# A change to a kernel

A Trainium2 kernel in raw Bass. Each change is traced through the code before it is run; then its result is given, and at the end why.

## The inputs

From the reference program:

~~~python
D_MODEL = 1024
BATCH = 1
SEQ = 1024
DEPTH = 2
DEC_BATCH = 1
DEC_SEQ = 64
PAST_LEN = 256
CHUNK = 64
Q_BLOCK = 128
N_EVEN = (DEPTH + 1) // 2
N_ODD = DEPTH // 2
HEAD_DIM = 64
H_A = 4
DK_A = HEAD_DIM
DV_A = 2 * HEAD_DIM
H_B = 8
DK_B = HEAD_DIM
H_C = D_MODEL // HEAD_DIM
C_PAST_CHUNKS = 8
C_BAND_PAST = C_PAST_CHUNKS * CHUNK
REL_CLIP = 256
D_FF = 4 * D_MODEL
NORM_EPS = 1e-6
A_QK = H_A * 2 * DK_A
A_V = H_A * DV_A
B_QK = H_B * DK_B
D_IN_EVEN = 2 * A_QK + A_V + 3 * B_QK + H_B
D_MIX = A_V + B_QK
NEG_INF = -1e30
kernel_name = 'hybrid_streaming_encoder_step'
_drawn_inputs = setup_inputs
def setup_inputs(seed: int = 0) -> dict:
    key = jax.random.key(seed)
    ks = jax.random.split(key, 32)
    def nrm(k, shape, scale=1.0):
        return scale * jax.random.normal(k, shape, jnp.float32)
    w_c = min(C_BAND_PAST, PAST_LEN)
    return {
        'x_prompt': nrm(ks[0], (BATCH, SEQ, D_MODEL)),
        'x_sample': nrm(ks[1], (DEC_BATCH, DEC_SEQ, D_MODEL)),
        'cache_a_k': nrm(ks[2], (N_EVEN, DEC_BATCH, PAST_LEN, H_A, 2 * DK_A)),
        'cache_a_v': nrm(ks[3], (N_EVEN, DEC_BATCH, PAST_LEN, H_A, DV_A)),
        'cache_b_k': nrm(ks[4], (N_EVEN, DEC_BATCH, PAST_LEN, H_B, DK_B)),
        'cache_b_v': nrm(ks[5], (N_EVEN, DEC_BATCH, PAST_LEN, H_B, DK_B)),
        'cache_b_logf': jax.nn.log_sigmoid(2.0 + nrm(ks[6], (N_EVEN, DEC_BATCH, PAST_LEN, H_B), 0.5)),
        'cache_c_k': nrm(ks[7], (N_ODD, DEC_BATCH, w_c, H_C, HEAD_DIM)),
        'cache_c_v': nrm(ks[8], (N_ODD, DEC_BATCH, w_c, H_C, HEAD_DIM)),
        'w_in_even': nrm(ks[9], (N_EVEN, D_MODEL, D_IN_EVEN), D_MODEL ** -0.5),
        'b_forget': 2.0 + nrm(ks[10], (N_EVEN, H_B), 0.1),
        'lam_q1': nrm(ks[11], (N_EVEN, DK_A), 0.1),
        'lam_k1': nrm(ks[12], (N_EVEN, DK_A), 0.1),
        'lam_q2': nrm(ks[13], (N_EVEN, DK_A), 0.1),
        'lam_k2': nrm(ks[14], (N_EVEN, DK_A), 0.1),
        'subln_g': 1.0 + nrm(ks[15], (N_EVEN, DV_A), 0.05),
        'w_out_even': nrm(ks[16], (N_EVEN, D_MIX, D_MODEL), D_MIX ** -0.5),
        'w_in_odd': nrm(ks[17], (N_ODD, D_MODEL, 3 * D_MODEL), D_MODEL ** -0.5),
        'rel_bias': nrm(ks[18], (N_ODD, H_C, 2 * REL_CLIP + 1), 0.5),
        'w_out_odd': nrm(ks[19], (N_ODD, D_MODEL, D_MODEL), D_MODEL ** -0.5),
        'g_pre_mix': 1.0 + nrm(ks[20], (DEPTH, D_MODEL), 0.05),
        'g_post_mix': 1.0 + nrm(ks[21], (DEPTH, D_MODEL), 0.05),
        'g_pre_ffn': 1.0 + nrm(ks[22], (DEPTH, D_MODEL), 0.05),
        'g_post_ffn': 1.0 + nrm(ks[23], (DEPTH, D_MODEL), 0.05),
        'w_ffn_up': nrm(ks[24], (DEPTH, D_MODEL, D_FF), D_MODEL ** -0.5),
        'w_ffn_down': nrm(ks[25], (DEPTH, D_FF, D_MODEL), D_FF ** -0.5),
    }
def setup_inputs(seed=0):
    import zlib
    import numpy as np
    out = dict(_drawn_inputs(seed))
    spreads = {}
    factors = {}
    for name, (base, spread) in spreads.items():
        noise = np.random.default_rng([zlib.crc32(name.encode()), seed]).standard_normal(out[name].shape)
        drawn = base * np.exp(spread * noise) if base else spread * noise
        out[name] = __import__('jax').numpy.asarray(drawn.astype(out[name].dtype))
    for name, factor in factors.items():
        out[name] = (out[name] * factor).astype(out[name].dtype)
    return out
~~~

## The kernel

This version passes the check below. Parts that the changes do not touch are left out, as marked.

~~~python
import concourse.bass as bass
from concourse import mybir
from contextlib import ExitStack, contextmanager
P = 128
D_MODEL, D_FF = 1024, 4096
KT_D = D_MODEL // P
N_PROMPT, N_SAMPLE, N_CACHE = 1024, 64, 256
TOK = N_PROMPT + N_SAMPLE
CHUNKS = [(0, 384), (384, 384), (768, 320)]
GROUPS = 8
FF_GROUPS = 8
KCOLS = N_PROMPT + N_CACHE + N_SAMPLE
# ... lines 13 to 73 left out
def stage_loads(units):
    return {f"ld{s}": 16 * sum(STAGE[u] == s for u in units) for s in range(3)}
def add(*counts):
    out = {}
    for c in counts:
        for name, v in c.items():
            out[name] = out.get(name, 0) + v
    return out
FROM_ONE = ("S", "ttr", "T", "tA", "tD", "pv", "oe", "oa", "ot", "ost")
def make_sections():
    out = []
    triple, quad = stage_loads(range(3)), stage_loads(range(4))
    def attention(layer, kind, g0, reps, proj):
        per = dict(qkhi=2, qklo=2, S=18, ttr=18, ex=18, ri=9, T=10, tA=10, pv=9, oe=9,
                   bias=16 if kind == "A" else 32, vc=16, kst=16, vst=16, evD=9 * proj)
        if kind == "A":
            per.update(tD=1, cs=9, comb=9, ms=9, rs=9, on2=9, ot=9, oa=9)
        else:
            per.update(tD=10, sc=18)
        if kind == "C":
            per.update(cm=1)
        if proj:
            per = add(per, dict(D=9, whi=3, wlo=3, kc=16, ost=16), triple)
        else:
            per = add(per, dict(D=8, evA=8, whi=9, wlo=9, os0=16, os1=16, os2=16, os3=16, ohi=21, olo=21, o7h=3, o7l=3),
                      stage_loads([3]), quad, quad)
        out.append(Section("ATT", layer, reps, per, units=3 if proj else 8, att=kind, g0=g0, proj=proj))
    for layer in (0, 1):
        n = 4 if layer == 0 else 3
        out.append(Section("T0", layer, 1, add(dict(D=3 * n, evD=9, whi=3, wlo=3, kc=16), triple), units=n))
        if layer == 0:
            attention(0, "A", 0, 1, True)
            attention(0, "A", 1, 3, True)
            attention(0, "B", 4, 3, True)
            attention(0, "B", 7, 1, False)
        else:
            attention(1, "C", 8, 1, True)
            attention(1, "C", 9, 6, True)
            attention(1, "C", 15, 1, False)
        out.append(Section("OUT", layer, 1, add(dict(D=16, evA=16, whi=8, wlo=8), quad, quad), units=8))
        for f, reps in ((0, 1), (1, FF_GROUPS - 2), (FF_GROUPS - 1, 1)):
            last = f == FF_GROUPS - 1
            nxt = 4 if not last else 3 if layer == 0 else 0
            per = add(dict(D=36, evD=36, uhi=12, um=12, uu=12, whi=4 + nxt, wlo=4 + nxt), quad, stage_loads(range(nxt)))
            out.append(Section("FF", layer, reps, per, units=8, f=f, last=last, nxt=nxt))
    base, unit, loaded = add(dict(whi=4, wlo=4), quad, {name: 1 for name in FROM_ONE}), 0, 4
    for s in out:
        s.base, s.unit, s.loaded = dict(base), unit, loaded
        unit += s.reps * s.units
        loaded += s.reps * s.per["wlo"]
        base = add(base, {name: v * s.reps for name, v in s.per.items()})
    assert base["wlo"] == unit == loaded
    return out, base, unit
SECTIONS, TOTALS, UNITS = make_sections()
def section(kind, layer, last=False):
    return next(s for s in SECTIONS if s.kind == kind and s.layer == layer and (not last or s.last))
NORMS = {0: dict(pre=("pre_mix", 0)), 1: dict(post=("post_mix", 0), pre=("pre_ffn", 0)),
         2: dict(post=("post_ffn", 0), pre=("pre_mix", 1)), 3: dict(post=("post_mix", 1), pre=("pre_ffn", 1)),
         4: dict(post=("post_ffn", 1))}
JOBS = [(n, c, part) for n in range(5)
        for c, part in (((0, "post"), (0, "pre"), (1, "post"), (2, "post"), (1, "pre"), (2, "pre")) if n % 2 else
                        ((0, "post"), (1, "post"), (0, "pre"), (2, "post"), (1, "pre"), (2, "pre"))) if part in NORMS[n]]
GAINS = [(which, layer) for which in ("pre_mix", "post_mix", "pre_ffn", "post_ffn") for layer in (0, 1)]
def nth_of(n, c, part):
    return [j for j in JOBS if j[2] == part].index((n, c, part))
AFTER_OUT = {
    "act": dict(post_rq=(-7.3, 1.3, 5.5), pre_hi0=(-5.75, 2.75, 7.4), pre_sq0=(-5.25, 3.25, 7.9), pre_hi1=(-4.8, 3.7, 8.4),
                pre_sq1=(-4.3, 4.2, 8.9), pre_rq=(-0.3, 7.5, 11.3)),
    "dve": dict(post_st=(-6.9, 1.5, 6.0), post_x0=(-6.75, 2.0, 6.4), post_x1=(-5.75, 2.75, 7.4), pre_lo0=(-4.75, 3.75, 8.4),
                pre_lo1=(-4.7, 4.95, 8.5), pre_red0=(-3.6, 6.05, 9.2), pre_red1=(-3.25, 6.1, 9.25), pre_st=(-0.05, 7.95, 11.8)),
    "pe": dict(post_stat=(-7.75, 0.75, 5.5), pre_stat=(-0.5, 7.5, 11.25)),
    "pool": dict(post_store=(-4.9, 3.6, 8)),
}
AFTER_FF = {
    "act": dict(post_rq=(1.05, 6.05, 10.9), pre_hi0=(2.5, 6.9, 12.5), pre_sq0=(2.9, 6.95, 12.9), pre_hi1=(3.5, 8.1, 13.5),
                pre_sq1=(3.9, 8.5, 13.9), pre_rq=(7.95, 12.6, 14.95)),
    "dve": dict(post_st=(2.05, 6.6), post_x0=(2.5, 6.9), post_x1=(3.5, 7.9), pre_lo0=(4.5,), pre_lo1=(4.6,),
                pre_red0=(6.2,), pre_red1=(6.25,), pre_st=(8.3,)),
    "pe": dict(post_stat=(0.75, 6, 10.25), pre_stat=(7.75, 11.75, 14.6)),
    "pool": dict(post_load=(0, 4, 8), post_store=(3.95, 8.5, 14)),
# ... lines 154 to 162 stand in the diff
    plan = AT_END if n == 4 else AFTER_OUT if n % 2 else AFTER_FF
    at = [(t, c, what) for what, ticks in plan[engine].items() for c, t in enumerate(ticks)]
    return [(c, what) for t, c, what in sorted(at) if start <= t < end]
SQUARES = {1: 2 * KT_D, 2: 3 * KT_D, 3: 2 * KT_D, 4: 3 * KT_D}
def squares_at(n, t=0):
    return sum(SQUARES[k] for k in range(1, n)) + t
def square_of(n, t):
    if n % 2:
        return 1 + t % 8 // 4, t in (0, 4)
    return t // KT_D, t % KT_D == 0
NORM_ON = 9
NORM_ON_FF = 5
OUT_TICK = 11
def build_program(nc, x_in, w_in, gains_in, subg_in, bf_in, lam_in, kcache, vcache, logf_cache, alibi, rel_bias,
                  ident_in, below_in, above_in, y_out, k_out, v_out, logf_out, vband_out):
    f32, f32r, bf16 = mybir.dt.float32, mybir.dt.float32r, mybir.dt.bfloat16
    ALU, ACT, AX = mybir.AluOpType, mybir.ActivationFunctionType, mybir.AxisListType
    ctx = ExitStack()
    with ctx:
        spot = [-(-nc.sbuf_base // 32) * 32]
        def place(name, offset, shape, dt=f32, size=4):
            for n in shape[1:]:
                size *= n
            assert offset + size <= nc.sbuf_usable_end, (name, offset, size)
            return nc.alloc_sbuf_tensor_at(name, shape, dt, offset=offset), offset + -(-size // 32) * 32
        def own(name, shape, dt=f32, size=4):
            t, spot[0] = place(name, spot[0], shape, dt, size)
            return t
        XH, XL = own("XH", [P, 8 * TOK], f32r), own("XL", [P, 8 * TOK], f32r)
        WH = [own(f"WH{s}", [P, 8 * P], f32r) for s in range(4)]
        WL = [own(f"WL{s}", [P, 8 * P], f32r) for s in range(4)]
        WS = [own(f"WS{s}", [P, 8 * P]) for s in range(3)]
        ident, mean = own("ident", [P, P]), own("mean", [P, P])
        below, above = own("below", [P, 192], bf16, 2), own("above", [P, 192], bf16, 2)
        G = own("G", [P, 8 * KT_D])
        RB = own("RB", [P, TOK])
        subg, bF, nlam = own("subg", [P, 1]), own("bF", [8, 1]), own("nlam", [P, 1])
        halfpow, eps = own("halfpow", [P, 1]), own("eps", [P, 1])
        NM, L, RI = (own(n, [P, 8]) for n in ("NM", "L", "RI"))
        stats = own("stats", [P, 14])
        CS, MS, RSO = (stats[:, 4 * n:4 * n + 4] for n in range(3))
        hold = stats[:, 12:13]
        r, xb = spot[0], 8 * TOK * 4
        assert r % 64 == 0
        XRES, _ = place("XRES", r, [P, 8 * TOK])
        U, _ = place("U", r, [P, 8 * TOK], f32r)
        ACC, z = place("ACC", r + xb, [P, 8 * TOK])
        QT, z1 = place("QT", z, [P, TOK])
        KT, z1 = place("KT", z1, [P, KCOLS])
        VT, z1 = place("VT", z1, [P, TOK])
        TU, z2 = place("TU", z, [P, 2, 384])
        TS, _ = place("TS", z2, [P, 2, 384])
        SQ, z1 = place("SQ", z1, [P, 2, 384])
        OC0, _ = place("OC0", z, [P, KT_D * CHUNKS[0][1]])
        PSO = RB
        PSX, z1 = place("PSX", z1, [P, 384])
        ZZH, z1 = place("ZZH", z1, [P, 2, 384])
        Qh, a = place("Qh", r, [P, QCOLS], f32r)
        Ql, a = place("Ql", a, [P, QCOLS], f32r)
        Kh, a = place("Kh", a, [P, KCOLS], f32r)
        Kl, a = place("Kl", a, [P, KCOLS], f32r)
        V, a = place("V", a, [P, 11, P])
        BIAS, a = place("BIAS", a, [P, 2, KCOLS])
        f0 = a
        PR, a = place("PR", a, [P, 2, 2, N_PROMPT])
        PT, a = place("PT", a, [P, 2, 8, P])
        OT, a = place("OT", a, [P, TOK])
        ON, a = place("ON", a, [P, 4, P])
        assert a <= z
        ZF, _ = place("ZF", f0, [8, KCOLS])
        FA, _ = place("FA", f0 + KCOLS * 4, [8, KCOLS])
        LF, f1 = place("LF", f0 + 4 * N_PROMPT * 4, [8, KCOLS])
        assert f0 + 2 * KCOLS * 4 <= r + xb + 8 * CHUNKS[0][1] * 4 and f1 <= f0 + (4 * N_PROMPT + 2 * 8 * P) * 4
        ZZ, f1 = place("ZZ", f0 + (4 * N_PROMPT + 2 * 8 * P) * 4, [8, KCOLS])
        LQ, f1 = place("LQ", f1, [P, 4, 64])
        LP, f1 = place("LP", f1, [P, 2])
        assert a <= f1 <= z
        NC, _ = place("NC", f0 - KCOLS * 4, [8, KCOLS])
        RB0, _ = place("RB0", z + (TOK + KCOLS + 384) * 4, [16, 513])
        RB1, _ = place("RB1", z + (2 * TOK + KCOLS) * 4, [16, 768])
# ... lines 243 to 258 left out
        sem = {n: semaphore(n) for n in names}
        sem.update({n: semaphore(n) for n in (
            "x0q hq lq wha wla fin x0h xi0 xi1 xi2 evG zz sq0 red xl0 xl1 xl2 xst0 xst1 xst2 "
            "sqo sum sqx tr ps sta zr zs nu rf gn ym ya yst xs xu hh hl").split()})
# ... lines 263 to 274 left out
        def ct(buf, c, k, n=1):
            o, w = CHUNKS[c]
            return buf[:, 8 * o + k * w:8 * o + (k + n) * w]
# ... lines 278 to 280 left out
        def norms_over(eng, first_attention):
            n = 0 if first_attention.layer == 0 else 2
            for name, each in (("hl", 2), ("ps", 1)):
                wait(eng, name, each * (nth_of(n, 2, "pre") + 1))
# ... lines 285 to 304 left out
        def _(sp):
# ... lines 306 to 330 left out
            for sec in SECTIONS:
# ... lines 332 to 343 left out
                elif sec.kind == "ATT":
# ... lines 345 to 347 left out
                    def bias(sec, i):
# ... lines 349 to 356 left out
                        for m in range(2):
                            if sec.att == "B":
                                row = bass.AP(nc_scr.tensor, (2 * (g - 4) + m) * KCOLS, [[0, P], [1, KCOLS]])
                                sp.dma_start(BIAS[:, m, :], row).then_inc(sem["bias"], 16)
                            elif sec.att == "C":
                                sp.dma_start(BIAS[:, m, 0:C_BAND], toep_scr[2 * (g - 8) + m, :, :]).then_inc(sem["bias"], 16)
                    def values(sec, i):
                        wait(sp, "pv", sec.at(i, "pv"))
                        sp.dma_start(V[:, 8:10, :], vcache[sec.g0 + i, :, :, :]).then_inc(sem["vc"], 16)
                    for i in range(sec.reps):
                        g = sec.g0 + i
                        if first and i == 0:
                            bias(sec, i)
                            values(sec, i)
                            if sec.layer == 0:
                                sp.wait_ge(sem["rels"], 16)
                                sp.dma_start(toep_scr, bass.AP(rel_t, P - 1, [[768, 16], [-1, P], [1, C_BAND]])).then_inc(sem["toep"], 16)
                                sp.dma_start(vband_out, vcache[8:16, :, :, :]).then_inc(sem["vb"], 16)
                        def heads(n, c, o0, o1):
                            t0, w = CHUNKS[c]
                            sp.wait_ge(sem["ost"], sec.at(i, "ost"))
                            sp.dma_start(ct(XL, c, o0, o1 - o0).bitcast(f32).rearrange("p (o w) -> p o w", w=w),
                                         o_scr[o0:o1, :, t0:t0 + w].rearrange("o p w -> p o w")).then_inc(sem[f"os{n}"], 16)
                        if not sec.proj:
                            heads(1, 0, 6, 7)
                            load_unit(sec, i, 0, 3, 3)
                        wait(sp, "evD", sec.at(i, "evD"))
                        sp.wait_ge(sem["kc"], sec.at(i, "kc"))
                        sp.dma_start(k_out[g, :, :], KT[:, :]).then_inc(sem["kst"], 16)
                        sp.dma_start(v_out[g, :, :], VT[:, :]).then_inc(sem["vst"], 16)
                        if sec.proj:
                            for u in range(3):
                                load_unit(sec, i, u, u, 3)
                            sp.wait_ge(sem["qkhi"], sec.at(i, "qkhi", 2))
                            sp.wait_ge(sem["qklo"], sec.at(i, "qklo", 2))
                            sp.wait_ge(sem["kst"], sec.at(i, "kst", 16))
                            sp.dma_start(KT[:, N_PROMPT:N_PROMPT + N_CACHE], kcache[g + 1, :, :]).then_inc(sem["kc"], 16)
                            after = (sec, i + 1) if i + 1 < sec.reps else (SECTIONS[SECTIONS.index(sec) + 1], 0)
                            bias(*after)
                            if not after[0].proj:
                                sp.wait_ge(sem["D"], sec.at(i, "D", 7))
                                heads(0, 0, 0, 6)
                            values(*after)
                            x = "oa" if sec.att == "A" else "oe"
                            sp.wait_ge(sem[x], sec.at(i, x, 9))
                            sp.dma_start(o_scr[g % GROUPS, :, :], OT[:, :]).then_inc(sem["ost"], 16)
                        else:
                            heads(2, 1, 0, 7)
                            heads(3, 2, 0, 7)
                            load_quad(sec, i, 1)
                            load_quad(sec, i, 5)
                elif sec.kind == "OUT":
                    load_quad(sec, None, 0)
                    load_quad(sec, None, 4)
                else:
                    with runs(sp, sec) as i:
                        load_quad(sec, i, 0)
                        load_quad(sec, i, 4, sec.nxt)
            o, w = CHUNKS[2]
            for k in range(0, KT_D, 2):
                sp.wait_ge(sem["ya"], k // 2 + 1)
                sp.dma_start(y_out[:, 8 * o + k * w:8 * o + (k + 2) * w], ct(ACC, 2, k, 2)).then_inc(sem["yst"], 16)
            sp.wait_ge(sem["yst"], 64)
            for name in ("kst", "vst", "ost"):
                sp.wait_ge(sem[name], TOTALS[name])
            sp.wait_ge(sem["fst"], 32)
            sp.wait_ge(sem["fnc"], 16)
            sp.wait_ge(sem["toep"], 16)
            sp.wait_ge(sem["vb"], 16)
            for c in range(3):
                sp.wait_ge(sem[f"xst{c}"], 48 if c == 2 else 64)
        @block.gpsimd
        def _(pool):
            def lo_unit(sec, i, k, u):
                pool.wait_ge(sem["whi"], sec.pick(i, sec.loaded + k + 1, sec.per["wlo"]))
                pool.tensor_tensor(WL[u][:, :], WS[STAGE[u]][:, :], WH[u][:, :].bitcast(f32), ALU.subtract)\
                    .then_inc(sem["wlo"], 1)
            def norm(n, c, what):
                o, w = CHUNKS[c]
                cols = slice(8 * o, 8 * (o + w))
                if what == "post_load" and n in (2, 4):
                    pool.wait_ge(sem["D"], section("FF", n // 2 - 1, True).at(None, "D", 12 + (8 * (c + 1) if n == 2 else 0)))
                    pool.wait_ge(sem[f"xst{c}"], 16 * (n - 1))
                    dst = ct(XRES, c, 0, 8) if n == 2 else ct(XH, c, 0, 8).bitcast(f32)
                    pool.dma_start(dst, x_scr[n - 2][:, cols]).then_inc(sem[f"xl{c}"], 16)
                elif what == "post_store":
                    pool.wait_ge(sem["xu"], 2 * nth_of(n, c, "post") + 2)
                    if n == 4:
                        pool.dma_start(y_out[:, cols], ct(ACC, c, 0, 8)).then_inc(sem[f"xst{c}"], 16)
                    else:
                        pool.dma_start(x_scr[n - 1][:, cols], ct(XRES, c, 0, 8)).then_inc(sem[f"xst{c}"], 16)
            def norm_at(n, tick):
                for c, what in norm_pieces("pool", n, tick, tick + 1):
                    norm(n, c, what)
            def sum_square(n, t):
                c, first = square_of(n, t)
                o, w = CHUNKS[c]
                pool.wait_ge(sem["sqo"], squares_at(n, t + 1))
                if first:
                    pool.tensor_copy(PSO[:, o:o + w], SQ[:, t % 2, 0:w]).then_inc(sem["sum"], 1)
                else:
                    pool.wait_ge(sem["sum"], squares_at(n, t))
                    pool.tensor_tensor(PSO[:, o:o + w], PSO[:, o:o + w], SQ[:, t % 2, 0:w], ALU.add).then_inc(sem["sum"], 1)
            pool.memset(mean[:, :], 0.5 / D_MODEL).then_inc(sem["ones"], 1)
            pool.memset(eps[:, :], EPS).then_inc(sem["ones"], 1)
            pool.memset(halfpow[:, :], -0.5).then_inc(sem["ones"], 1)
            pool.wait_ge(sem["ones"], 3)
            pool.wait_ge(sem["ps"], 3)
            pool.memset(ZZ[:, :], 0.0).then_inc(sem["zz"], 1)
            for sec in SECTIONS:
                if sec.kind == "T0":
                    for s in range(9 if sec.layer == 1 else 0):
                        norm_at(2, NORM_ON + s)
                elif sec.kind == "ATT":
                    if sec.g0 % GROUPS == 0:
                        norms_over(pool, sec)
                        pool.memset(Qh[:, TOK:QCOLS].bitcast(f32), 0.0).then_inc(sem["pad"], 1)
                        pool.memset(Ql[:, TOK:QCOLS].bitcast(f32), 0.0).then_inc(sem["pad"], 1)
                        if sec.layer == 0:
                            pool.wait_ge(sem["flogf"], 2)
                            pool.dma_start(logf_out[:, 0:N_PROMPT], LF[:, 0:N_PROMPT]).then_inc(sem["fst"], 16)
                            pool.dma_start(logf_out[:, N_PROMPT:TOK], LF[:, N_PROMPT + N_CACHE:]).then_inc(sem["fst"], 16)
                            pool.wait_ge(sem["fscan"], 2)
                            pool.dma_start(nc_scr, NC[:, :]).then_inc(sem["fnc"], 16)
                    with runs(pool, sec) as i:
                        def rstd(k):
                            s, j = sec.spot(k)
                            q = 2 * (s % 2) + j
                            pool.wait_ge(sem["ms"], sec.at(i, "ms", k + 1))
                            pool.tensor_tensor(RSO[:, q:q + 1], MS[:, q:q + 1], halfpow[:, 0:1], ALU.pow)\
                                .then_inc(sem["rs"], 1)
                        for k in range(9):
                            if sec.att == "A":
                                rstd(k)
                        if sec.proj:
                            pool.wait_ge(sem["wlo"], sec.pick(i, sec.loaded + 2, sec.per["wlo"]))
                            lo_unit(sec, i, 2, 2)
                        else:
                            def lo_outputs(c):
                                if c == 0:
                                    pool.wait_ge(sem["olo"], sec.at(i, "olo", 3))
                                for o in range(0 if c else 3, 7):
                                    pool.wait_ge(sem["ohi"], sec.at(i, "ohi", 7 * c + o + 1))
                                    pool.tensor_tensor(ct(XL, c, o), ct(XL, c, o).bitcast(f32), ct(XH, c, o).bitcast(f32), ALU.subtract)\
                                        .then_inc(sem["olo"], 1)
                            lo_outputs(0)
                            lo_unit(sec, i, 0, 3)
                            lo_outputs(1)
                            lo_unit(sec, i, 1, 0)
                            lo_unit(sec, i, 2, 1)
                            lo_outputs(2)
                            for k in range(3, 9):
                                lo_unit(sec, i, k, (k - 1) % 4)
                elif sec.kind == "OUT":
                    n = 1 + 2 * sec.layer
                    for c, (t0, w) in enumerate(CHUNKS):
                        if c == 0:
                            pool.wait_ge(sem["S"], sec.at(None, "S"))
                        else:
                            pool.wait_ge(sem["D"], sec.at(None, "D", 1))
                        if n == 3:
                            pool.wait_ge(sem[f"xst{c}"], 32)
                        src = x_in if n == 1 else x_scr[1]
                        pool.dma_start(ct(XRES, c, 0, 8), src[:, 8 * t0:8 * (t0 + w)]).then_inc(sem[f"xl{c}"], 16)
                    for t in range(16):
                        sum_square(n, t)
                        norm_at(n, t - OUT_TICK)
                        if 4 <= t < 8:
# ... lines 525 to 544 left out
        def _(act):
# ... lines 546 to 550 left out
            def norm(n, c, what):
                w = CHUNKS[c][1]
                h = int(what[-1]) if what[-1].isdigit() else 0
                if what.endswith("rq"):
                    j, cols = JOBS.index((n, c, what[:-3])), slice(CHUNKS[c][0], CHUNKS[c][0] + w)
# ... lines 556 to 564 left out
                else:
                    act.wait_ge(sem["xu"], 2 * nth_of(n, c, "post") + h + 1)
                if what[:-1] == "pre_sq":
                    act.activation(ct(ACC, c, 4 * h, 4), ct(XRES, c, 4 * h, 4), ACT.Square).then_inc(sem["sqx"], 1)
                else:
                    for k in range(4 * h, 4 * h + 4):
                        ins = act.activation(ct(XH, c, k), ct(XRES, c, k), ACT.Copy, scale=gain(NORMS[n]["pre"], k))
                    ins.then_inc(sem["hh"], 1)
            def norm_at(n, tick):
                for c, what in norm_pieces("act", n, tick, tick + 1):
                    norm(n, c, what)
# ... lines 576 to 585 left out
            for k in range(2):
                ins = act.activation(ct(XH, 0, k), ct(XRES, 0, k), ACT.Copy, scale=gain(("pre_mix", 0), k))
# ... lines 588 to 591 left out
            for k in range(2, 4):
                ins = act.activation(ct(XH, 0, k), ct(XRES, 0, k), ACT.Copy, scale=gain(("pre_mix", 0), k))
# ... lines 594 to 617 left out
            for sec in SECTIONS:
# ... lines 619 to 631 left out
                elif sec.kind == "ATT":
# ... lines 633 to 645 left out
                    with runs(act, sec) as i:
# ... lines 647 to 667 left out
                        def output_hi(c, o):
                            n = 1 + c if c else o // 6
                            act.wait_ge(sem[f"os{n}"], sec.at(i, f"os{n}", 16))
                            act.copy(ct(XH, c, o), ct(XL, c, o).bitcast(f32)).then_inc(sem["ohi"], 1)
                        def last_output_hi(c):
# ... lines 673 to 675 left out
                            act.copy(ct(XH, c, 7), OT[:, t0:t0 + w]).then_inc(sem["o7h"], 1)
# ... lines 677 to 745 left out
                        else:
                            act.wait_ge(sem["evA"], sec.at(i, "evA", 8))
                            for h in range(2):
                                act.activation(ct(ACC, 0, 4 * h, 4), OC0[:, 4 * h * CHUNKS[0][1]:4 * (h + 1) * CHUNKS[0][1]], ACT.Square)\
                                    .then_inc(sem["sq0"], 1)
                elif sec.kind == "OUT":
                    for t in range(16):
# ... lines 753 to 756 left out
                        act.activation(ct(ACC, c, 4 * q + u), ps[:, (t + 2) % 6, 0:w], ACT.Copy, scale=gain(("post_mix", sec.layer), 4 * q + u))\
# ... lines 758 to 762 left out
                else:
                    with runs(act, sec) as i:
# ... lines 765 to 775 left out
                        def gains(t):
                            for v in (2 * t, 2 * t + 1):
                                act.wait_ge(sem["sqo"], squares_at(2 + 2 * sec.layer, v + 1))
                                acc = ct(ACC, t // 4, v % 8)
                                act.activation(acc, acc, ACT.Copy, scale=gain(("post_ffn", sec.layer), v % 8)).then_inc(sem["gn"], 1)
                        for t in range(12):
# ... lines 782 to 785 left out
                            for v in (2 * t, 2 * t + 1) if sec.last else ():
                                act.wait_ge(sem["evD"], sec.at(i, "evD", 12 + v + 1))
                                square(2 + 2 * sec.layer, v, ct(ACC, c, v % 8)).then_inc(sem["sqo"], 1)
# ... lines 789 to 798 left out
        def _(dve):
# ... lines 800 to 802 left out
            def norm(n, c, what):
                part, step = what.split("_")
# ... lines 805 to 807 left out
                if step == "red0":
                    dve.wait_ge(sem["sqx"], 2 * nth_of(n, c, "pre") + 2)
                    dve.tensor_tensor(ct(ACC, c, 0, 4), ct(ACC, c, 0, 4), ct(ACC, c, 4, 4), ALU.add).then_inc(sem["tr"], 1)
                elif step == "red1":
                    k = nth_of(n, c, "pre")
                    dve.wait_ge(sem["tr"], 2 * k + 1)
                    dve.tensor_tensor(ct(ACC, c, 0, 2), ct(ACC, c, 0, 2), ct(ACC, c, 2, 2), ALU.add).then_inc(sem["tr"], 1)
# ... lines 815 to 817 left out
                    dve.tensor_tensor(PSX[:, 0:w], ct(ACC, c, 0), ct(ACC, c, 1), ALU.add).then_inc(sem["ps"], 1)
                elif step == "st":
# ... lines 820 to 825 left out
                elif (n, c) == (4, 2) and step in ("m0", "a0", "m1", "a1"):
# ... lines 827 to 831 left out
                    if step[0] == "m":
                        for k1 in (k, k + 2):
                            acc = ct(ACC, c, k1, 2).rearrange("p (k w) -> p k w", k=2)
                            dve.tensor_tensor(acc, acc, factor(c, 2), ALU.mult).then_inc(sem["ym"], 1)
                            dve.wait_ge(sem["ym"], k1 // 2 + 1)
                            dve.tensor_tensor(ct(ACC, c, k1, 2), ct(XH, c, k1, 2).bitcast(f32), ct(ACC, c, k1, 2), ALU.subtract).then_inc(sem["ya"], 1)
                elif n == 4 and step in ("m0", "m1"):
# ... lines 839 to 841 left out
                    acc = ct(ACC, c, 4 * h, 4).rearrange("p (k w) -> p k w", k=4)
                    dve.tensor_tensor(acc, acc, factor(c, 4), ALU.mult).then_inc(sem["xs"], 1)
                elif n == 4 and step in ("a0", "a1"):
                    h, k0 = int(step[1]), nth_of(n, c, "post")
                    dve.wait_ge(sem["xs"], 2 * k0 + h + 1)
                    dve.wait_ge(sem[f"xl{c}"], 16 * n)
                    dve.tensor_tensor(ct(ACC, c, 4 * h, 4), ct(XH, c, 4 * h, 4).bitcast(f32), ct(ACC, c, 4 * h, 4), ALU.subtract).then_inc(sem["xu"], 1)
                elif step in ("x0", "x1"):
                    h, k0 = int(step[1]), nth_of(n, c, "post")
# ... lines 851 to 855 left out
                    if n % 2 and c == 0:
                        for k in range(4 * h, 4 * h + 4):
                            ins = dve.scalar_tensor_tensor(out=ct(ACC, c, k), in0=oc0(k), scalar=gain(NORMS[n]["post"], k),
                                                           in1=RB[:, cols], op0=ALU.mult, op1=ALU.mult)
                    else:
                        acc = ct(ACC, c, 4 * h, 4).rearrange("p (k w) -> p k w", k=4)
                        ins = dve.tensor_tensor(acc, acc, factor(c, 4), ALU.mult)
                    ins.then_inc(sem["xs"], 1)
                    dve.wait_ge(sem["xs"], 2 * k0 + h + 1)
                    dve.wait_ge(sem[f"xl{c}"], 16 * n)
                    dve.tensor_tensor(ct(XRES, c, 4 * h, 4), ct(XRES, c, 4 * h, 4), ct(ACC, c, 4 * h, 4), ALU.subtract).then_inc(sem["xu"], 1)
                elif step in ("lo", "lo0", "lo1"):
                    for h in range(2) if step == "lo" else (int(step[2]),):
                        dve.wait_ge(sem["hh"], 2 * nth_of(n, c, "pre") + h + 1)
                        for k in range(4 * h, 4 * h + 4):
                            ins = dve.scalar_tensor_tensor(out=ct(XL, c, k), in0=ct(XRES, c, k), scalar=gain(NORMS[n]["pre"], k),
                                                           in1=ct(XH, c, k).bitcast(f32), op0=ALU.mult, op1=ALU.subtract)
                        ins.then_inc(sem["hl"], 1)
            def norm_at(n, tick):
                for c, what in norm_pieces("dve", n, tick, tick + 1):
                    norm(n, c, what)
            def scaled(n, c):
                dve.wait_ge(sem["rf"], JOBS.index((n, c, "pre")) + 1)
            def empty_qkv(c, u, bank):
# ... lines 880 to 883 left out
                elif u == 1 and c < 2:
                    dve.scalar_tensor_tensor(out=KT[:, t0:t0 + w], in0=bank[:, 0:w], scalar=-1.0, in1=RB[:, t0:t0 + w],
                                             op0=ALU.mult, op1=ALU.mult).then_inc(sem["evD"], 1)
                elif u == 1:
# ... lines 888 to 897 left out
            def low_weights(n, u):
                dve.wait_ge(sem["whi"], n + 1)
                wait(dve, "wlo", n)
                dve.tensor_tensor(WL[u][:, :], WS[STAGE[u]][:, :], WH[u][:, :].bitcast(f32), ALU.subtract).then_inc(sem["wlo"], 1)
            def statistics(c, what):
                for step in what.split():
                    norm(0, c, "pre_" + step)
            def low_first(k0):
                dve.wait_ge(sem["hh" if k0 else "hq"], 1)
                for k in range(k0, k0 + 2):
                    ins = dve.scalar_tensor_tensor(out=ct(XL, 0, k), in0=ct(XRES, 0, k), scalar=gain(("pre_mix", 0), k),
                                                   in1=ct(XH, 0, k).bitcast(f32), op0=ALU.mult, op1=ALU.subtract)
# ... lines 910 to 912 left out
                dve.tensor_tensor(WL[0][:, half], WS[0][:, half], WH[0][:, half].bitcast(f32), ALU.subtract)\
# ... lines 914 to 926 left out
            for sec in SECTIONS:
                if sec.kind == "T0" and sec.layer == 0:
# ... lines 929 to 961 left out
                    dve.tensor_tensor(nlam[:, :], LP[:, 1:2], LP[:, 0:1], ALU.subtract).then_inc(sem["lam"], 1)
# ... lines 963 to 966 left out
                    for t0, t1, to in ((0, N_PROMPT, 0), (N_PROMPT, TOK, N_PROMPT + N_CACHE)):
                        dve.scalar_tensor_tensor(out=LF[:, to:to + t1 - t0], in0=ZF[:, t0:t1], scalar=0.0, in1=FA[:, t0:t1],
                                                 op0=ALU.min, op1=ALU.subtract).then_inc(sem["flogf"], 1)
                elif sec.kind == "T0":
# ... lines 971 to 975 left out
                    def pieces(c, what):
                        for step in what.split():
# ... lines 978 to 981 left out
                    pieces(2, "post_st post_x0")
# ... lines 983 to 988 left out
                elif sec.kind == "ATT":
# ... lines 990 to 994 left out
                    def low_queries(n):
                        dve.wait_ge(sem["qkhi"], n)
                        dve.tensor_tensor(Ql[:, 0:TOK], QT[:, :], Qh[:, 0:TOK].bitcast(f32), ALU.subtract).then_inc(sem["qklo"], 1)
                    def low_keys(n):
                        dve.wait_ge(sem["qkhi"], n)
                        dve.tensor_tensor(Kl[:, :], KT[:, :], Kh[:, :].bitcast(f32), ALU.subtract).then_inc(sem["qklo"], 1)
# ... lines 1001 to 1015 left out
                    with runs(dve, sec) as i:
# ... lines 1017 to 1071 left out
                        def empty_dense(t):
# ... lines 1073 to 1076 left out
                            elif u == 1:
# ... lines 1078 to 1089 left out
                        def low_unit(u):
# ... lines 1091 to 1093 left out
                            dve.tensor_tensor(WL[u][:, :], WS[u][:, :], WH[u][:, :].bitcast(f32), ALU.subtract).then_inc(sem["wlo"], 1)
# ... lines 1095 to 1101 left out
                        for s in range(len(sec.slots) + 2):
# ... lines 1103 to 1107 left out
                            if s == 0:
                                dve.wait_ge(sem["T"], sec.at(i, "T", 1))
                                for o in range(-1, 3):
# ... lines 1111 to 1116 left out
                                    dve.tensor_tensor(ct(XL, 0, o), ct(XL, 0, o).bitcast(f32), ct(XH, 0, o).bitcast(f32), ALU.subtract)\
# ... lines 1118 to 1127 left out
                            if not sec.proj and s in (4, 8, 10):
# ... lines 1129 to 1131 left out
                                dve.tensor_tensor(ct(XL, c, 7), OT[:, t0:t0 + w], ct(XH, c, 7).bitcast(f32), ALU.subtract)\
# ... lines 1133 to 1148 left out
                elif sec.kind == "OUT":
                    dve.wait_ge(sem["sq0"], 2 * (sec.layer + 1))
                    for k in (4, 2, 1):
                        wait(dve, "red", 3 * sec.layer + (0, 2, 1, 0, 0)[k])
                        out = ct(ACC, 0, 0, k) if k > 1 else PSO[:, 0:CHUNKS[0][1]]
                        dve.tensor_tensor(out, ct(ACC, 0, 0, k), ct(ACC, 0, k, k), ALU.add).then_inc(sem["red"], 1)
# ... lines 1155 to 1158 left out
                elif sec.kind == "FF":
                    with runs(dve, sec) as i:
                        for t in range(12):
# ... lines 1162 to 1175 left out
                            dve.tensor_tensor(ct(U, c, 4 + u), TS[:, t % 2, 0:w], ct(U, c, u).bitcast(f32), ALU.subtract)\
# ... lines 1177 to 1179 left out
                        for t in range(12):
                            c, u = t // 4, t % 4
                            w = CHUNKS[c][1]
                            for v in (2 * t, 2 * t + 1):
                                dve.wait_ge(sem["D"], sec.at(i, "D", 12 + v + 1))
                                acc = ct(ACC, c, 2 * u + v % 2)
# ... lines 1186 to 1205 left out
        def _(pe):
            def norm(n, c, what):
                part, step = what.split("_")
                w, j = CHUNKS[c][1], JOBS.index((n, c, part))
                if step == "stat":
                    if part == "post":
# ... lines 1212 to 1216 left out
                    else:
                        src = PSX[:, 0:w]
                        pe.wait_ge(sem["ps"], nth_of(n, c, "pre") + 1)
                    wait(pe, "nu", j - 1)
                    pe.matmul(ps[:, 6 + j % 2, 0:w], mean[:, :], src, start=True, stop=True).then_inc(sem["sta"], 1)
            def norm_until(n, tick, since=0.25):
                for c, what in norm_pieces("pe", n, tick - since, tick):
                    norm(n, c, what)
# ... lines 1225 to 1229 left out
            def step(bank, c, slot, n=None, tick=None):
                for m in range(N_MM):
                    if n is not None and m % 6 == 0:
                        norm_until(n, tick - 1 + m / N_MM)
                    ins = product(bank, CHUNKS[c][1], c, slot, 0, m, XH, KT_D, (XL, 0))
# ... lines 1235 to 1238 left out
            def h_ready(n, c):
                pe.wait_ge(sem["hl"], 2 * nth_of(n, c, "pre") + 2)
# ... lines 1241 to 1243 left out
            for sec in SECTIONS:
                if sec.kind == "T0":
                    if sec.layer == 0:
                        at = {(2, 12): 0, (6, 0): 1, (8, 0): 2}
                        for s in range(12):
# ... lines 1249 to 1251 left out
                            elif s >= 6:
# ... lines 1253 to 1255 left out
                            for m in range(N_MM):
# ... lines 1257 to 1261 left out
                                elif (s, m) == (0, 6):
                                    pe.wait_ge(sem["hl"], 1)
                                elif (s, m) == (0, 12):
                                    weights(sec, None, u)
                                    pe.wait_ge(sem["hl"], 2)
                                elif u == 0 and m % 12 == 0:
# ... lines 1268 to 1270 left out
                                ins = product(ps[:, s % 6 if s < 11 else 7, :], CHUNKS[c][1], c, u, 0, m, XH, KT_D, (XL, 0))
# ... lines 1272 to 1285 left out
                elif sec.kind == "ATT":
# ... lines 1287 to 1289 left out
                    with runs(pe, sec) as i:
# ... lines 1291 to 1349 left out
                        def outputs(k):
# ... lines 1351 to 1359 left out
                            for n, (o, v, t) in enumerate(tiles):
                                ends = dict(start=n == 0, stop=n == len(tiles) - 1)
# ... lines 1362 to 1375 left out
                        for s in range(len(sec.slots) + 2):
                            p0, turn_at, p1 = slot_products(sec.pace, s)
                            for p in range(p0, p1 + 1):
# ... lines 1379 to 1383 left out
                                if p == turn_at:
# ... lines 1385 to 1389 left out
                                    elif s < len(sec.slots) + 1:
# ... lines 1391 to 1402 left out
                                else:
# ... lines 1404 to 1407 left out
                                    elif m == 0:
# ... lines 1409 to 1415 left out
                                ins = product(ps[:, bank, :], CHUNKS[c][1], c, u, 0, m, XH, KT_D, (XL, 0))
# ... lines 1417 to 1421 left out
                elif sec.kind == "OUT":
# ... lines 1423 to 1469 left out
def kernel(**inputs):
# ... lines 1471 to 1514 left out
    arrays = dict(
# ... lines 1516 to 1519 left out
    outputs = dict(y_out=(P, 8 * TOK), k_out=(16, P, KCOLS), v_out=(16, P, TOK), logf_out=(8, TOK), vband_out=(8, P, 2, P))
# ... lines 1521 to 1545 left out
~~~

## The check

Each version is built for the chip and then run in the instruction-level simulator with its race detector on. The run must end, and the outputs must be finite and agree with the reference within bounds. A version can fail by a data race, a semaphore race, a deadlock, NaN or inf, wrong values, a read of memory that it has not written, or a refusal by the build. The simulator fills memory that was never written with NaN and refuses most reads of bytes that still belong to an earlier tile.

## Change 1, to the kernel above

~~~diff
--- before.py
+++ after.py
@@ -154,9 +154,9 @@
 }
 AT_END = {
     "act": dict(post_rq=(1.2, 6.05, 9.2)),
-    "dve": dict(post_st=(1.7, 6.6, 9.7), post_m0=(1.75, 6.9, 9.75), post_a0=(1.8, 8.1, 9.8), post_m1=(2.75, 9.1, 10.75), post_a1=(2.8, 9.2, 10.8)),
+    "dve": dict(post_st=(1.7, 6.6, 9.05), post_m0=(1.75, 6.9, 9.75), post_a0=(1.8, 8.1, 9.8), post_m1=(2.75, 9.1, 10.75), post_a1=(2.8, 99, 10.8)),
     "pe": dict(post_stat=(0.75, 5.75, 8.75)),
-    "pool": dict(post_load=(-2.9, -2.8, -2.7), post_store=(3.6, 9.5)),
+    "pool": dict(post_load=(-2.9, -2.8, -2.7), post_store=(3.6, 9.5), post_a1=(99, 9.3)),
 }
 LAST_TICK = 13
 def norm_pieces(engine, n, start, end):
~~~

### Trace

1. The diff has one hunk, in the `AT_END` table used for `n == 4`.
   - In the `"dve"` row, `post_st` for c=2 moves from 9.7 to 9.05.
   - In the same row, `post_a1` for c=1 moves from 9.2 to 99.
   - In the `"pool"` row, a key `post_a1=(99, 9.3)` is added, giving c=0 tick 99 and c=1 tick 9.3.
   - Buffers concerned: the upper half of `ACC` c=1, `XH` c=1 and `RB` columns of c=2. Semaphores concerned: `xu`, `xs`, `xl1`, `xst1`, and those of `post_st`. No shape, bank or placement changes.

2. How a tick becomes an instruction. `at = [(t, c, what) for what, ticks in plan[engine].items() for c, t in enumerate(ticks)]`, filtered by `start <= t < end`. `LAST_TICK = 13` stands beside it. A piece at 99 lies far past that limit. The DVE tail loop is left out, but 99 can be emitted only if some loop asks for tick 99. The same table puts c=0 at 99 on Pool, which reads as "never". So DVE's `norm` is called with `post_a1` for c=0 (2.8) and c=2 (10.8), and not for c=1.

3. Does Pool emit the c=1 piece instead? `norm_at` calls `norm(4, 1, "post_a1")` for tick 9. Pool's `norm` is printed whole. It computes `o, w` and `cols`, then tests `if what == "post_load" and n in (2, 4)` and `elif what == "post_store"`. The string `post_a1` matches neither, so the call returns with no instruction and no increment. The hunk adds no branch. The subtraction exists only in DVE's `norm`, under `elif n == 4 and step in ("a0", "a1")`.

4. Counting `xu`. `nth_of(n, c, "post")` numbers the post jobs: three each for n=1 to 4, always in order c=0,1,2, so (1,0) is 0, (4,0) is 9, (4,1) is 10 and (4,2) is 11.
   - First trip: (1,0) gives `xu` 1 and 2 through `x0` and `x1`.
   - Middle trip: (3,2), index 8, brings it to 18.
   - (4,0): a0 and a1 bring it to 20.
   - (4,1): a0 at 8.1 gives 21; a1 is absent.
   - (4,2): the branch `(n, c) == (4, 2)` increments `ym` and `ya`, never `xu`.
   The final value is 21. Could another printed instruction raise `xu`? The only printed increments are those in DVE's `norm`, and the passing numbering leaves no spare one, since each wait is exactly `2*k+h+1` or `2*k+2`.

5. Who waits for the missing count? Pool's `post_store` for c=1 at 9.5 does `pool.wait_ge(sem["xu"], 2 * nth_of(n, c, "post") + 2)`, which is 2·10+2 = 22. The value stops at 21, so Pool never issues `y_out[:, cols]` for c=1. SP ends with `sp.wait_ge(sem[f"xst{c}"], 48 if c == 2 else 64)`. `xst1` receives 16 for each of n=1,2,3, making 48, and the fourth 16 depends on the blocked store. SP therefore waits for 64 for ever too.

6. Does the moved `post_st` fail earlier? Sorted DVE order near tick 9 becomes st(c2) 9.05, then m1(c1) 9.1, then m0(c2) 9.75. PE places the c=2 statistic at 8.75, and ACT places `post_rq` c=2 at 9.2. The body of `st` is in left-out lines. The printed data it would touch, columns of c=2, is disjoint from `ACC` c=1 and from the c=1 columns of `RB`. Is there a cycle? The c=2 statistic needs the squares, whose ACT and Pool producers do not wait on m1 of c=1 in any printed line. Nothing here is shown to block sooner.

7. Would c=2 stall without a1 of c=1? Its `ym` wait is `k1 // 2 + 1` and its `ya` output feeds SP's four stores. None counts `xu`, so those can finish. `m1` of c=1 raises `xs` as before, so the `xs` counts hold.

8. Is there a build refusal? No new operand is created, so there is no engine rule to break. Unwritten memory or wrong values in `y_out` c=1 would require the run to end, and it cannot.

9. Weighing: the absent subtraction for c=1 leaves `xu` at 21 against a wait for 22. That holds on every schedule, and no race or reordered `st` is shown to come before it. The forecast is that Pool, and behind it SP, will wait for ever.

Verdict before the run: it deadlocks (chance of passing: 4 in 100).

### Result

The version deadlocked.

~~~text
DeadlockException: Deadlock detected!
simulate(): machine quiescent with 5 timeline(s) still parked — deadlock:
  The program has branches, so an instruction said to be still to come may never run.
  Core 0: PL is stuck at I-1467 (DMACopy, kernel.py:445): s_xu (Sem180) is 21 and must be >= 22. Everything found on this core that adds to it has run; DVE I-7565 (TensorTensor, kernel.py:848) is the last in program order.
  Core 0: DVE is stuck at I-17062 (EventSemaphore, just after kernel.py:837): barrier_Pool_Activation_PE_DVE_SP_release (Sem97) is 0 and must be >= 1. PL I-17067 (EventSemaphore) would add 4, but comes 4 instructions after I-1467, where PL is stuck.
  Core 0: ACT is stuck at I-17058 (EventSemaphore, just after kernel.py:560): barrier_Pool_Activation_PE_DVE_SP_release (Sem97) is 0 and must be >= 1. PL I-17067 (EventSemaphore) would add 4, but comes 4 instructions after I-1467, where PL is stuck.
  Core 0: SP is stuck at I-796 (EventSemaphore): s_xst1 (Sem163) is 48 and must be >= 64. PL I-1467 (DMACopy, kernel.py:445) would add 16, but PL is stuck at it.
  Core 0: PE is stuck at I-17060 (EventSemaphore, just after kernel.py:1221): barrier_Pool_Activation_PE_DVE_SP_release (Sem97) is 0 and must be >= 1. PL I-17067 (EventSemaphore) would add 4, but comes 4 instructions after I-1467, where PL is stuck.
~~~

## Trying a fix

Steps 3 to 5 found it. PL is stuck at I-1467, the c=1 `post_store`, with s_xu 21 against 22; SP's s_xst1 48 against 64 follows. The "pool" entry `post_a1=(99, 9.3)` has no branch; Pool must supply the subtraction and its increment.

~~~diff
--- before.py
+++ after.py
@@ -440,4 +440,8 @@
                     dst = ct(XRES, c, 0, 8) if n == 2 else ct(XH, c, 0, 8).bitcast(f32)
                     pool.dma_start(dst, x_scr[n - 2][:, cols]).then_inc(sem[f"xl{c}"], 16)
+                elif n == 4 and what == "post_a1":
+                    pool.wait_ge(sem["xs"], 2 * nth_of(n, c, "post") + 2)
+                    pool.wait_ge(sem[f"xl{c}"], 16 * n)
+                    pool.tensor_tensor(ct(ACC, c, 4, 4), ct(XH, c, 4, 4).bitcast(f32), ct(ACC, c, 4, 4), ALU.subtract).then_inc(sem["xu"], 1)
                 elif what == "post_store":
                     pool.wait_ge(sem["xu"], 2 * nth_of(n, c, "post") + 2)
~~~

Pool waits for `xs` 22, raised by DVE's c=1 `m1`, and `xl1` 64, then raises `xu` to 22 before its own store. DVE reached the final barrier while Pool was stuck in the same tick, so those waits can be met. The new risk is a second engine raising `xu`; its increment follows all of DVE's through `xs`. Unprinted reads of `ACC` and the moved `post_st` leave a small doubt. Chance of passing: 91 in 100.

The patched version passed the check.

The run confirms that Pool's new branch brings `xu` to 22, that the simulator's race detector reports nothing with its waits on `xs` and `xl1` in place, and that the outputs agree with the reference; the patched version was not run on a chip. The patch cures the fault and gives up nothing of the change: `post_a1` of c=1 stays on Pool and `post_st` of c=2 stays at 9.05. No other printed key in a "pool" row lacks a branch.

## Why change 1 failed

The deciding rule comes from the code: a wait needs as many emitted increments as it names, and a table entry emits one only where the engine's `norm` has a branch for its name. Before the change DVE's `elif n == 4 and step in ("a0", "a1")` answered both pieces of c=1. A chip would hang too, because the Trainium skill's page "Debugging Trainium Hangs" lists unsatisfiable semaphore waits as a cause.

The trace in hindsight. Step 3 decided it, by finding no branch for `post_a1` in Pool's `norm`; steps 4 and 5 gave the exact counts, which the message repeats. Step 2 inferred from `LAST_TICK = 13`, with the tail loop left out, that tick 99 is never emitted; the final `xu` value agrees. Step 6 rested on the unprinted body of `post_st`; the stuck list shows no earlier block. The patched version keeps `post_st` at 9.05 and passes the simulator, which settles that doubt for the check, not for a chip.

To carry over. When a schedule table moves a named piece to another engine, check that the new engine's handler has a branch for that name, and recount the semaphore which the piece used to raise against the waits on it.
